# A change to a kernel

A Trainium2 kernel in Tile. Each change is traced through the code before it is run; then its result is given, and at the end why.

## The inputs

From the reference program:

~~~python
D_MODEL = 1024
BATCH = 1
SEQ = 1024
DEPTH = 1
DEC_BATCH = 1
DEC_SEQ = 2048
PAST_LEN = 128
N_META = 16
GRID_W = 64
EPS = 1e-6
NEG = -1e30
NA_HEADS = 8
NA_HEAD_DIM = 64
NA_WIDTH = NA_HEADS * NA_HEAD_DIM
NA_WIN_ROWS = 8
NA_WIN_COLS = 16
NA_QBLOCK = 16
NA_KCOLS = 32
ML_HEADS = 4
ML_HEAD_DIM = 128
ML_WIDTH = ML_HEADS * ML_HEAD_DIM
ML_CHUNK = 64
ML_CONV = 3
SPLITS = (NA_WIDTH, NA_WIDTH, NA_WIDTH, NA_WIDTH, 2 * ML_WIDTH, ML_WIDTH, ML_WIDTH, ML_WIDTH, 4 * ML_HEADS, 2 * D_MODEL)
N_IN = sum(SPLITS)
SPLIT_IDX = tuple(int(s) for s in np.cumsum(SPLITS)[:-1])
GATE_OFF = 4 * NA_WIDTH + 5 * ML_WIDTH
kernel_name = 'hybrid_na_mlstm_encoder'
_drawn_inputs = setup_inputs
def setup_inputs(seed: int = 0) -> dict:
    key = jax.random.key(seed)
    ks = jax.random.split(key, 16)
    f32 = jnp.float32
    nrm = jax.random.normal
    x_prompt = nrm(ks[0], (BATCH, SEQ, D_MODEL), f32)
    x_sample = nrm(ks[1], (DEC_BATCH, DEC_SEQ, D_MODEL), f32)
    meta_tokens = nrm(ks[2], (N_META, D_MODEL), f32)
    g_pre = 1.0 + 0.02 * nrm(ks[3], (DEPTH, D_MODEL), f32)
    w_in = nrm(ks[4], (DEPTH, D_MODEL, N_IN), f32) * (D_MODEL ** -0.5)
    b_in = 0.02 * nrm(ks[5], (DEPTH, N_IN), f32)
    fb = jnp.linspace(3.0, 6.0, ML_HEADS, dtype=f32)
    b_in = b_in.at[:, GATE_OFF + ML_HEADS:GATE_OFF + 2 * ML_HEADS].add(fb)
    b_in = b_in.at[:, GATE_OFF + 3 * ML_HEADS:GATE_OFF + 4 * ML_HEADS].add(fb)
    na_rpb = 0.1 * nrm(ks[6], (DEPTH, NA_HEADS, 2 * NA_WIN_ROWS - 1, 2 * NA_WIN_COLS - 1), f32)
    ml_conv_w = nrm(ks[7], (DEPTH, ML_CONV, 2 * ML_WIDTH), f32) * (ML_CONV ** -0.5)
    ml_head_g = 1.0 + 0.02 * nrm(ks[8], (DEPTH, ML_WIDTH), f32)
    w_a = nrm(ks[9], (DEPTH, NA_WIDTH, D_MODEL), f32) * (NA_WIDTH ** -0.5)
    w_b = nrm(ks[10], (DEPTH, ML_WIDTH, D_MODEL), f32) * (ML_WIDTH ** -0.5)
    w_out = nrm(ks[11], (DEPTH, D_MODEL, D_MODEL), f32) * (D_MODEL ** -0.5)
    g_post = 1.0 + 0.02 * nrm(ks[12], (DEPTH, D_MODEL), f32)
    return {'x_prompt': x_prompt, 'x_sample': x_sample, 'meta_tokens': meta_tokens, 'g_pre': g_pre,
            'w_in': w_in, 'b_in': b_in, 'na_rpb': na_rpb, 'ml_conv_w': ml_conv_w, 'ml_head_g': ml_head_g,
            'w_a': w_a, 'w_b': w_b, 'w_out': w_out, 'g_post': g_post}
def setup_inputs(seed=0):
    import zlib
    import numpy as np
    out = dict(_drawn_inputs(seed))
    spreads = {}
    factors = {'na_rpb': 17.943, 'ml_head_g': 13.156, 'g_post': 12.096}
    for name, (base, spread) in spreads.items():
        noise = np.random.default_rng([zlib.crc32(name.encode()), seed]).standard_normal(out[name].shape)
        drawn = base * np.exp(spread * noise) if base else spread * noise
        out[name] = __import__('jax').numpy.asarray(drawn.astype(out[name].dtype))
    for name, factor in factors.items():
        out[name] = (out[name] * factor).astype(out[name].dtype)
    return out
~~~

## The kernel

This version passes the check below. Parts that the changes do not touch are left out, as marked.

~~~python
from collections import deque
from contextlib import ExitStack
import numpy as np
import concourse.bass as bass
import concourse.tile as tile
from concourse import mybir
F32 = mybir.dt.float32
F32R = mybir.dt.float32r
I32 = mybir.dt.int32
AF = mybir.ActivationFunctionType
ALU = mybir.AluOpType
PSUM = bass.MemoryType.PSUM
DRAM = bass.MemoryType.DRAM
P = 128
TCARGS = dict(schedule_with_timeline_sim=True)
D = 1024
KT = D // P
NM = 16
NIN = 6672
TP, TS = 1024, 2048
SEQLEN = (TP, TS)
EPS = 1e-6
NEG = -(2.0 ** 100)
BIG = 1e30
C_NQ, C_NK, C_NV, C_NZ = 0, 512, 1024, 1536
C_MQ, C_MK, C_MV, C_MZ, C_MO, C_GA, C_GB = 2048, 2560, 3072, 3584, 4096, 4624, 5648
NB_FM = 52
RPB_BASE, RPB_W = 4 * 32 + 16, 15 * 32 + 16
HALF = 528
WU = 264
CB = 2
BL = CB * P
LO_DVE = (0, 1)
BANKS = dict(pj=3, tr=2, sc=1, sm=2)
FIRST = (("S", ((0, 0, (C_NQ, C_NZ, C_GA, C_GA + 512, C_GA + 1024, C_GA + 1536)),
                (1, 0, (C_MQ, C_MK, C_NQ, C_NK, C_NZ)), (1, 1024, (C_MQ, C_MK, C_NQ, C_NK, C_NZ)))),)
PLAN = ((0, 0, "akt"),) + FIRST + ((1, 0, "Gt"), (1, 1024, "Gth"), (1, 0, "h"), ("f", 0, 0), ("f", 0, 1), ("f", 1, 0), ("f", 1, 1), ("f", 1, 2), ("f", 1, 3))
STEPS = (("ml", 0, (), 0.5), ("na", 0, (0, 1), 0.88), ("ml", 1, (), 0.5), ("na", 1, (0, 1, 2, 3), 0.58))
KC0 = (0, 8, 24, 40)
KCN = (24, 32, 32, 24)
OFFC = (15, 7, 7, 7)
S_K = 0.5 * 128 ** -0.5
MAGIC = float(0x5F3759DF)
FM_COLS = [c + P * j for c in (C_NQ, C_NK, C_NZ, C_MQ, C_MK) for j in range(4)] + [C_GA + P * j for j in range(16)]
TM_COLS = [(C_NV, 256), (C_NV + 256, 256), (C_MV, 256), (C_MV + 256, 256), (C_MZ, 256), (C_MZ + 256, 256), (C_MO, WU), (C_MO + WU, WU)]
def _weight_units():
    return ([("i", x, P) for x in FM_COLS] + [("t", *c, a) for c in TM_COLS for a in range(2)]
            + [("m", f, P) for f in range(KT)] + [("o", c, a) for c in range(4) for a in range(2)])
def _row_types(R):
    out = []
    for t in range(R // 8):
        if t == 0:
            out.append((0, 0, 11))
        elif t == R // 8 - 1:
            out.append((2, R - 12, 12))
        else:
            out.append((1, 8 * t - 4, 15))
    return out
def _consts():
    onehot = np.zeros((64, 4, 8, 16), np.float32)
    for cb in range(4):
        for ic in range(16):
            c0 = min(max(cb * 16 + ic - 8, 0), 48)
            onehot[c0, cb, :, ic] = 1.0
    for ir in range(8):
        onehot[49 + ir, :, ir, :] = 1.0
    masks = np.zeros((3, 64, 16, 64), np.float32)
    R = 32
    for typ, tl in ((0, 0), (1, 1), (2, R // 8 - 1)):
        _, lo, n = _row_types(R)[tl]
        slots = list(range(lo, lo + n))
        slots = [None] + slots if typ == 2 else slots + [None]
        for si, row in enumerate(slots):
# ... lines 74 to 80 left out
            for ir in range(8):
                r0 = min(max(tl * 8 + ir - 4, 0), R - 8)
                if row is not None and not r0 <= row < r0 + 8:
                    masks[typ, 49 + ir, si] = NEG
# ... lines 85 to 88 left out
    trimask = np.where(np.stack([le, ge]), 0.0, -BIG).astype(np.float32)
    return dict(
        onehot=onehot.reshape(64, 512),
        masks=masks.reshape(3, 64, 1024),
# ... lines 93 to 96 left out
def _bc(ap, off, n, parts=P):
    return bass.AP(tensor=ap.tensor, offset=ap.offset + off, ap=[[0, parts], [1, n]])
NBW = 4
C512, C256 = 0.235, 0.12
A_NA, A_D, A_A, A_G = 1.1, 1.63, 1.82, 1.3
class K:
    def __init__(self, tc, ins, outs):
        self.tc, self.nc = tc, tc.nc
        self.xs = []
        self.i, self.o = ins, outs
        self.wreq, self.wraw, self.wrdy, self.wout = deque(), deque(), deque(), 0
        self.wseen, self.wkept, self.xkept = set(), {}, {}
        self.rwait = {}
        self.xput, self.turn, self.last, self.turns = deque(), 0, None, False
        self.need = False
        self.bg, self.XF, self.XS, self.sb, self.staged = deque(), {}, {}, {}, deque()
        self.hold, self.early = deque(), True
    def rsqrt8(self, pool, v, shape):
        nc = self.nc
        y = pool.tile(shape, F32, name="nwy", bufs=2)
        t = pool.tile(shape, F32, name="nwt", bufs=2)
        nc.vector.tensor_scalar(y.bitcast(I32), v.bitcast(I32), 1, None, op0=ALU.logical_shift_right)
        nc.vector.tensor_scalar(y.bitcast(I32), y.bitcast(I32), -1.0, MAGIC, op0=ALU.mult, op1=ALU.add)
        for n in range(3):
            nc.vector.scalar_tensor_tensor(t, y, 0.25 ** n, y, op0=ALU.mult, op1=ALU.mult)
            nc.vector.tensor_tensor(t, t, v, op=ALU.mult)
            nc.vector.scalar_tensor_tensor(y, t, 3.0, y, op0=ALU.subtract, op1=ALU.mult)
        return y
    def behind(self, *ins):
        for x in ins:
            self.tc.keep_in_program_order(x)
    def psum(self, tag, shape):
        return self.pp.tile(shape, F32, name=tag, tag=tag, bufs=BANKS[tag])
    def mm3(self, out, ah, al, bh, bl, start=True, stop=True, **more):
        mm = self.nc.tensor.matmul
        mm(out, ah, bh, start=start, stop=False, **more)
        mm(out, ah, bl, start=False, stop=False, **more)
        mm(out, al, bh, start=False, stop=stop, **more)
    def setup(self, ctx):
        tc, nc, i = self.tc, self.nc, self.i
        self.cp = cp = ctx.enter_context(tc.tile_pool(name="cp", bufs=1))
        self.dp = dp = ctx.enter_context(tc.tile_pool(name="dp", bufs=1, space=DRAM))
        self.pp = ctx.enter_context(tc.tile_pool(name="pp", bufs=2, space=PSUM))
        self.ident = cp.tile([P, P], F32, name="ident")
        nc.sync.dma_start(self.ident, i["eye"])
        warm = cp.tile([P, 1], F32, name="warm")
        nc.gpsimd.memset(warm, 0.0)
        nc.scalar.activation(warm, warm, AF.Square)
        self.ones = cp.tile([P, P], F32, name="ones")
# ... lines 146 to 148 left out
        for _ in range(4):
            nc.tensor.matmul(p, self.ones, o, start=True, stop=True)
    def gain(self, name):
        g = self.wp.tile([P, D], F32, name="gain", bufs=1)
        self.nc.sync.dma_start(g, _bc(self.i[name], 0, D))
        return g
    def setup2(self):
        nc, i, cp, dp = self.nc, self.i, self.cp, self.dp
        self.bfm = cp.tile([P, NB_FM], F32, name="bfm")
        nc.sync.dma_start(self.bfm, i["b_fm"])
        self.bfh = cp.tile([P, NB_FM], F32, name="bfh")
        nc.vector.tensor_scalar(self.bfh, self.bfm, 0.5, None, op0=ALU.mult)
        self.cw = cp.tile([P, 24], F32, name="cw")
# ... lines 162 to 164 left out
        self.hg = cp.tile([P, 4], F32, name="hg")
        nc.sync.dma_start(self.hg, i["head_g"])
        nc.vector.tensor_scalar(self.hg, self.hg, -0.125, None, op0=ALU.mult)
        t = lambda n, s: dp.tile(s, F32, name=n)
# ... lines 169 to 185 left out
    def wload(self, most=2):
        while self.wreq and sum(x[1] is not None for x in self.wraw) < most:
            key, src, nk, w = self.wreq.popleft()
            raw = None
            if key[0] == "s":
                raw = self.sload(*key[1:])
            elif key not in self.wseen:
                self.wseen.add(key)
                raw = self.wrp[0].tile([P, 4 * WU], F32, name="wraw", bufs=self.wrp[1])
                self.nc.sync.dma_start(raw[:, :nk * w], src)
            self.wraw.append((key, raw, nk, w))
    def wpump(self, most=NBW, parts=1, copy=None):
        nc, wp = self.nc, self.wp
        self.wload()
        while self.wraw and self.wout < most:
            key, raw, nk, w = self.wraw.popleft()
            n = nk * w
            hi = wp.tile([P, 4 * WU], F32R, name="whi", bufs=NBW)
            lo = wp.tile([P, 4 * WU], F32R, name="wlo", bufs=NBW)
# ... lines 205 to 211 left out
            else:
# ... lines 213 to 220 left out
                for x, part in ((hi, "h"), (lo, "l")):
                    d = self.dp.tile([P, n], F32, name=f"w{part}{len(self.wkept)}")
# ... lines 223 to 229 left out
    def wflush(self, most=99):
        for _ in range(min(most, len(self.hold))):
            d, x = self.hold.popleft()
            self.nc.sync.dma_start(d[:, :], x)
    def wtake(self, n):
        self.wpump()
        return [self.wrdy.popleft() for _ in range(n)]
    def wdone(self, n=1):
        self.wout -= n
        self.wpump()
    def rsum(self, xs, res, first=None):
        nc, wp = self.nc, self.wp
        ss = wp.tile([P, 5], F32, name="ss", bufs=2)
        nc.gpsimd.memset(ss, 1.0)
        todo = list(enumerate(xs))
        if first:
            todo.insert(0, (len(xs), first))
        for q, (xr, n) in todo:
            junk = wp.tile([P, D], mybir.dt.bfloat16, name="xsq", tag="thT", bufs=1)
            nc.scalar.activation(junk[:n], xr[:n], AF.Square, accum_out=ss[:n, q:q + 1])
            yield
        m = len(todo)
        nc.vector.tensor_scalar(ss[:, :m], ss[:, :m], 1.0 / D, EPS, op0=ALU.mult, op1=ALU.add)
        res.append(self.rsqrt8(wp, ss[:, :m], [P, m]))
        yield
    def rdiag(self, r, xr):
        dg = xr[:, :512].rearrange("p (q t) -> p q t", q=4)
        for q in range(4):
            if q % 2:
                self.nc.scalar.activation(dg[:, q], self.ident, AF.Copy, scale=r[:, q:q + 1])
            else:
                self.nc.vector.tensor_scalar(dg[:, q], self.ident, r[:, q:q + 1], None, op0=ALU.mult)
        return dg.rearrange("p q t -> p (q t)")
    def rrows(self, dg, out, tag):
        p = self.psum(tag, [P, 512])
        self.nc.tensor.matmul(p, self.ones, dg, start=True, stop=True)
        self.nc.scalar.activation(out, p, AF.Copy)
    def xparts(self):
        while self.xput:
            self.nc.sync.dma_start(*self.xput.popleft())
        return [self.wp.tile([P, KT, HALF], F32R, name=n, bufs=2) for n in ("xh", "xl")]
    def xsplit(self, x, xt, e, base, gpre):
        nc = self.nc
        for k in (2 * e, 2 * e + 1):
            g, v = gpre[:, k:k + 1], xt[:, k % 2]
            h = x[0][:, k, base:base + v.shape[1]]
            nc.scalar.activation(h, v, AF.Copy, scale=g)
            nc.vector.scalar_tensor_tensor(x[1][:, k, base:base + v.shape[1]], v, g, h.bitcast(F32), op0=ALU.mult, op1=ALU.subtract)
    def tokens(self, s, t0, js, pool, n):
        src = self.i["x_prompt" if s == 0 else "x_sample"]
        out = []
        for j in js:
            xr = pool.tile([P, D], F32, name="xr", bufs=n)
            self.nc.sync.dma_start(xr, src[t0 + P * j:t0 + P * (j + 1), :])
            out.append((xr, P))
        return out
    def xtload(self, s, t0, e, pool, n):
        xt = pool.tile([P, 2, 512], F32, name="xt", tag="xr", bufs=n)
        self.nc.sync.dma_start(xt, self.i["xt"][2 * s + t0 // 512, e].rearrange("p (k t) -> p k t", k=2))
        return xt
    def opening(self, xp):
        nc, wp, cp = self.nc, self.wp, self.cp
        self.gpre = cp.tile([P, KT], F32, name="gpre")
        nc.sync.dma_start(self.gpre, self.i["g_pre"])
        nc.vector.tensor_scalar(self.gpre, self.gpre, -0.125, None, op0=ALU.mult)
        xm = cp.tile([P, KT, NM], F32, name="xm")
# ... lines 296 to 300 left out
        mt = xp.tile([P, D], F32, name="xr", bufs=9)
# ... lines 302 to 323 left out
        for _ in self.rsum(toks, res, (mt, NM)):
            pass
        self.rc = cp.tile([P, 9], F32, name="rc")
        self.rr = wp.tile([P, 2, 512], F32, name="rr", tag="gain", bufs=1)
        self.rm = cp.tile([P, NM], F32, name="rm")
        dt = wp.tile([P, HALF], F32, name="dt", tag="thT", bufs=1)
# ... lines 330 to 335 left out
        def rows():
            self.rrows(dg, self.rr[:, 0], "sm")
            p = self.psum("sm", [P, 512])
            nc.tensor.matmul(p[:, :NM], self.ones[:NM], dm, start=True, stop=True)
            nc.scalar.activation(self.rm, p[:, :NM], AF.Copy)
        self.rwait[0, 0] = rows
    def build_half(self, s, t0, res):
        nc, wp = self.nc, self.wp
        if (s, t0) in self.xkept:
# ... lines 345 to 347 left out
            for name, part in zip(("xh", "xl"), self.xkept[s, t0]):
                x.append(wp.tile([P, KT, HALF], F32R, name=name, bufs=2))
# ... lines 350 to 352 left out
            res.append(tuple(x))
            return
        if (s, t0) in self.XF:
            xts = [self.xfload(self.XF[s, t0], e) for e in range(4)]
# ... lines 357 to 365 left out
            self.xkeep(s, t0, x)
            return
        if s == 0:
            xts = self.xnext or [self.xtload(s, t0, e, wp, 4) for e in range(4)]
# ... lines 370 to 375 left out
            if not self.done:
                p = self.psum("sm", [P, 512])
                nc.tensor.matmul(p[:, :KT], self.ident, g, start=True, stop=True)
                g = self.cp.tile([P, KT], F32, name="gx")
# ... lines 380 to 392 left out
            def rows():
                self.rrows(dg, self.rr[:, 1], "sm")
                self.xp.close()
            self.rwait[s, t0] = rows
        else:
# ... lines 398 to 403 left out
            rr = wp.tile([P, 512], F32, name="rx", tag="thT", bufs=1)
# ... lines 405 to 421 left out
    def xkeep(self, s, t0, x):
        where = [j for j, g in enumerate(PLAN) if g[:2] == (s, t0 // 1024 * 1024)]
        self.XF.pop((s, t0), None)
        if where[-1] - where[0] >= len(where):
            self.xkept[s, t0] = []
            for x, part in zip(x, "hl"):
                d = self.dp.tile([P, KT, 512], F32, name=f"x{part}{s}_{t0}")
                self.xput.extend((d[:, k, :], x[:, k, :512].bitcast(F32)) for k in range(KT))
                self.xkept[s, t0].append(d)
    def beside(self):
        self.turn += 1
        if self.bg and self.turn % 2 == 0:
            if next(self.bg[0], "end") == "end":
                self.bg.popleft()
        if self.xput and self.turn % 2:
            self.nc.sync.dma_start(*self.xput.popleft())
    def fm_evac(self, col, s, t0, meta, chunks, ps):
# ... lines 439 to 441 left out
        st = wp.tile([P, HALF], F32, name="st", bufs=4)
        m = NM if meta else 0
        n = 512 + m
        for (c0, c1), p in zip(chunks, ps):
# ... lines 446 to 454 left out
            elif C_NZ <= col < C_MQ:
                zb = wp.tile([P, HALF], F32, name="st", bufs=4)
# ... lines 457 to 476 left out
        if meta and C_NK <= col < C_NV:
            km = wp.tile([P, 64], F32, name="km", bufs=1)
# ... lines 479 to 482 left out
    def fm_half(self, col, w, x, s, t0, meta, done=None, tags=None, late=None):
# ... lines 484 to 489 left out
        ps = [self.psum(next(tags), [P, 512]) for _ in chunks] if tags else []
        nq = len(chunks)
        step = 2 if nq == 1 else 4
        order = [(q, k) for q in range(nq) for k in range(KT)] if tags is None else [(q, k) for k in range(KT) for q in range(nq)]
        for j, (q, k) in enumerate(order):
            c0, c1 = chunks[q]
            if q == len(ps):
                ps.append(self.psum("pj", [P, 512]))
            self.mm3(ps[q][:, :c1 - c0], w[0][:, k, :], w[1][:, k, :], x[0][:, k, c0:c1], x[1][:, k, c0:c1],
                     start=k == 0, stop=k == KT - 1)
            if j == len(order) - 1:
                if done:
                    done()
# ... lines 503 to 509 left out
    def tm_unit(self, col, halves, wd):
        nc, wp = self.nc, self.wp
        ws = self.wtake(2)
        bb = wp.tile([P, WU], F32, name="bb", bufs=2)
        nc.sync.dma_start(bb[:, :wd], _bc(self.i["b_in"], col, wd))
        todo = []
        for x, s, t0, meta in halves:
            base = NM if meta else 0
            todo += [(x, s, base + 2 * P * j, P, 2, t0 + 2 * P * j) for j in range(2)]
            if meta and not (C_MZ <= col < C_GA - wd):
                todo.append((x, s, 0, NM, 1, None))
        for j, (x, s, c, n, cnt, tok) in enumerate(todo):
            st = wp.tile([P, 2, WU], F32, name="stT", bufs=4)
            for a in range(cnt):
# ... lines 524 to 526 left out
                for k in range(KT):
# ... lines 528 to 532 left out
                    if k == 3:
                        if j == len(todo) - 1 and a == cnt - 1:
                            self.wdone()
                        yield 12 * C256
                if j == len(todo) - 1 and a == cnt - 1:
                    self.wdone()
                if s == 0:
# ... lines 540 to 546 left out
    def tm_store(self, col, wd, s, n, cnt, tok, st):
        nc, wp = self.nc, self.wp
        def rows(d, c0, c1, lo):
            return d[lo:lo + n * cnt, c0:c1].rearrange("(a p) c -> p a c", p=n)
        f = col % 512
        if C_MZ <= col < C_MO:
            th = wp.tile([P, 2, WU], F32, name="thT", bufs=1)
# ... lines 554 to 556 left out
        elif col >= C_MO:
            c0 = col - C_MO
            no = min(wd, 512 - c0)
            if wd > no:
                g = wd - no
# ... lines 562 to 585 left out
    def prebuild(self, s, t0):
        nc, wp, dp = self.nc, self.wp, self.dp
        rr = self.rr
        if s:
            rr = wp.tile([P, 2, 512], F32, name="rr", tag="gain", bufs=1)
# ... lines 591 to 599 left out
        for c in range(2):
            self.XF[s, t0 + 512 * c] = dp.tile([P, KT, 512], F32, name=f"xf{s}_{t0 + 512 * c}")
        xf = [self.XF[s, t0 + 512 * c] for c in range(2)]
        xs = self.XS[s, t0] = [dp.tile([P, 4, 512], F32, name=f"xs{s}_{t0}_{j}") for j in range(4)]
        for e in range(2):
# ... lines 605 to 616 left out
            s1 = self.s0.tile([P, 2, 512], F32, name="s1", bufs=1)
# ... lines 618 to 629 left out
    def xfload(self, d, e):
        xt = self.wp.tile([P, 2, 512], F32, name="xt", tag="xr", bufs=4)
        self.nc.sync.dma_start(xt, d[:, 2 * e:2 * e + 2, :])
        return xt
    SORDER = (1, 6, 5, 2, 7, 4, 3)
    def sstage(self, s, t0, u):
        a1, a2 = self.XF[s, t0], self.XF[s, t0 + 512]
        s1, s2, s3, s4 = self.XS[s, t0]
        d, e = {1: (a1, 0), 2: (a1, 2), 3: (s4, 0), 4: (a2, 2), 5: (s1, 0), 6: (s2, 0), 7: (s3, 0)}[u]
        self.staged.append([self.xfload(d, e), self.xfload(d, e + 1)])
    def sfactor(self, u):
        nc = self.nc
        xh, xl = self.sf[u]
        for j, x in enumerate(self.staged.popleft()):
            h = xh[:, 2 * j:2 * j + 2]
            self.behind(nc.scalar.activation(h, x, AF.Copy))
            self.behind(nc.vector.tensor_tensor(xl[:, 2 * j:2 * j + 2], x, h.bitcast(F32), op=ALU.subtract))
    def sbegin(self, s, t0):
# ... lines 648 to 653 left out
        r = [self.s0.tile([P, KT, 512], F32R, name=n) for n in ("r0h", "r0l")]
        q = [self.s0.tile([P, 4, 512], F32R, name=n) for n in ("r1h", "r1l")]
# ... lines 656 to 664 left out
    def sorder(self, visits):
        n = sum(len(v[2]) for v in visits)
        out = [(0, u) for u in (1, 6, 5, 2, 7)]
        for m in range(1, n):
            out += [(m, 1), (m - 1, 4), (m - 1, 3), (m, 6), (m, 5), (m, 2), (m, 7)]
        return out + [(n - 1, 4), (n - 1, 3)]
    def sload(self, n, u):
        c = self.sdq[n][2]
        u0 = self.unit["i", c, P]
        b = self.sb.setdefault(n, {})
        def get(i, j, pool, name, tag, bufs):
            x = pool.tile([P, 4 * WU], F32, name=name, tag=tag, bufs=bufs) if tag == "wraw" else pool.tile([P, 2 * 512], F32, name=name, tag=tag, bufs=bufs)
            x = x[:, :1024].rearrange("p (a c) -> p a c", a=2)
            for a in range(2):
                self.nc.sync.dma_start(x[:, a], self.i["wu"][u0 + j + 2 * a, :, 512 * i:512 * i + 512])
            b[i, j] = x
# ... lines 681 to 685 left out
        elif u == 2:
            get(1, 0, self.s0, "b21", "b21", 1)
        return True
    def ssum(self, n, u):
        b, sub = self.sb[n], lambda *x: self.behind(self.nc.vector.tensor_tensor(*x, op=ALU.subtract))
        if u == 6:
            sub(b[0, 0], b[0, 1], b[0, 0])
            b["t"] = self.s0.tile([P, 2, 512], F32, name="t2", bufs=1)
            sub(b["t"], b[1, 1], b[0, 0])
        elif u == 7:
            sub(b[0, 1], b[1, 1], b[0, 1])
        elif u == 4:
            sub(b["t"], b[1, 0], b["t"])
        return {1: b[0, 0], 6: b.get("t"), 5: b[0, 0], 2: b.get((1, 0)), 7: b[0, 1], 4: b.get("t"), 3: b.get((1, 1))}[u]
    def scol(self, col):
        bi = (col // P) if col < 4608 else 36 + (col - 4624) // P
        return self.bfm[:, bi:bi + 1]
    def sout(self, col, s, t, st):
        if C_MQ <= col < C_MV:
            dst, lo = (self.MQ if col < C_MK else self.MK)[s][(col % 512) // P], NM + t
        elif col >= C_GA:
            dst, lo = self.GT[s][(col - C_GA) // P], t
        else:
            dst, lo = (self.NQ, self.NK, None, self.NZ)[col // 512][s][(col % 512) // P], t
        self.nc.sync.dma_start(dst[:, lo:lo + 512], st[:, :512])
    def ssnap(self, p, col):
        x = self.wp.tile([P, 2, WU], F32, name="sn", tag="stT", bufs=4).rearrange("p a c -> p (a c)")[:, :512]
        self.nc.scalar.activation(x, p, AF.Identity, bias=self.scol(col))
        return x
    def sadd(self, p, x, col, s, t):
        nc = self.nc
        st = self.wp.tile([P, HALF], F32, name="st", bufs=4)
        o = st[:, :512]
        if col < C_NK:
            v = lambda y: y.rearrange("p (r b c) -> p r b c", r=8, b=4)
            nc.vector.tensor_tensor(o.rearrange("p (b r c) -> p r b c", r=8, b=4), v(p), v(x), op=ALU.add)
        else:
            nc.vector.tensor_tensor(o, p, x, op=ALU.add)
        if C_NZ <= col < C_MQ:
            th = self.wp.tile([P, HALF], F32, name="st", bufs=4)[:, :512]
            nc.scalar.activation(th, o, AF.Tanh, scale=0.5)
            nc.vector.scalar_tensor_tensor(o, th, 1.0, o, op0=ALU.add, op1=ALU.mult)
        elif col >= C_GA:
            nc.scalar.activation(o, o, AF.Tanh, scale=0.5)
        self.sout(col, s, t, st)
    def sdirect(self, p, col, s, t):
        nc = self.nc
        st = self.wp.tile([P, HALF], F32, name="st", bufs=4)
# ... lines 734 to 736 left out
        b = self.scol(col)
        if col < C_NK:
            nc.scalar.activation(o.rearrange("p (b r c) -> p r b c", r=8, b=4), p.rearrange("p (r b c) -> p r b c", r=8, b=4),
                                 AF.Identity, bias=b)
        elif C_NZ <= col < C_MQ:
            th = self.wp.tile([P, HALF], F32, name="st", bufs=4)[:, :512]
            nc.scalar.activation(th, p, AF.Tanh, bias=bh, scale=0.5)
            nc.scalar.activation(o, p, AF.Identity, bias=b)
            nc.vector.scalar_tensor_tensor(o, th, 1.0, o, op0=ALU.add, op1=ALU.mult)
        elif col >= C_GA:
            nc.scalar.activation(o, p, AF.Tanh, bias=bh, scale=0.5)
        else:
# ... lines 749 to 751 left out
        s, t0, c, _ = self.sdq[n]
# ... lines 753 to 770 left out
    def sstream(self, visits, nxt):
        nc = self.nc
        x = [self.wp.tile([P, KT, HALF], F32R, name=n, bufs=2) for n in ("xh", "xl")]
# ... lines 774 to 776 left out
        self.sq = {}
        ends = [j == len(self.sdq) - 1 or self.sdq[j + 1][3] != self.sdq[j][3] for j in range(len(self.sdq))]
        after = None
        seen = 0
        for n, u in self.sorder(visits):
            s, t0, c, v = self.sdq[n]
            if u == 1:
                q = self.sq[n] = dict(done=set())
                for a in range(2):
                    q["C", a] = self.psum(("pj", "pj", "pj", "sc")[(2 * n + a) % 4], [P, 512])
                if n == 0 and len(visits) > 1:
                    self.bg.append(self.prebuild(*visits[1][:2]))
                if ends[n]:
                    while self.bg:
                        if next(self.bg[0], "end") == "end":
                            self.bg.popleft()
                    if v + 1 < len(visits):
                        for w in (1, 6):
                            self.sstage(*visits[v + 1][:2], w)
# ... lines 796 to 813 left out
            if ends[n]:
                if v + 1 < len(visits):
                    if u == 3 and v + 2 < len(visits):
                        self.bg.append(self.prebuild(*visits[v + 2][:2]))
                    vs, vt = visits[v + 1][:2]
# ... lines 819 to 825 left out
        for _ in after:
# ... lines 827 to 829 left out
    def layout(self, cols):
        tiles = lambda *x: [c + P * j for c in x for j in range(4)]
        fm = dict(a=tiles(C_MQ, C_MK), k=tiles(C_NK), q=tiles(C_NQ), z=tiles(C_NZ), G=tiles(C_GA, C_GA + 512), h=tiles(C_GA + 1024, C_GA + 1536), t=[])
        tm = dict(t=[(C_MO, WU), (C_MO + WU, WU)] + [(c, 256) for c in (C_MV, C_MV + 256, C_MZ, C_MZ + 256, C_NV, C_NV + 256)])
        f, t = sum((fm[c] for c in cols), []), sum((tm.get(c, []) for c in cols), [])
        jobs = [("fm", f[j:j + 4]) for j in range(0, len(f), 4)]
        return jobs[:1] + [("tm", c) for c in t] + jobs[1:]
    def requests(self):
        self.unit = unit = {k: j for j, k in enumerate(_weight_units())}
        for item in PLAN:
            if item[0] == "S":
                for n, u in self.sorder(item[1]):
                    self.wreq.append((("s", n, u), None, KT, P))
                continue
            s, t0, cols = item
            if s == "f":
                keys = [("m", f, P) for f in range(KT)] + [("o", c, a) for c in range(4) for a in range(2)]
            else:
                keys = []
                for kind, c in self.layout(cols):
                    keys += [("i", x, P) for x in c] if kind == "fm" else [("t", *c, a) for a in range(2)]
            for k in keys:
                nk, w = (KT, P) if k[0] in "im" else (4, k[2] if k[0] == "t" else 256)
                self.wreq.append((k, self.i["wu"][unit[k], :, :nk * w], nk, w))
    def spread(self, gen, chunks, until=None):
        steps = 22 if until is None else 12
        def side(last=False):
            nonlocal acc, over
            acc += steps / chunks
            while not over and (acc >= 1.0 or last):
                acc -= 1.0
                x = next(gen, "end")
                over = x == "end" or (until is not None and x == until)
                if x == "wait":
                    break
        acc, over = 0.0, False
        return side
    def group(self, s, t0, meta, cols, reuse, nxt):
        todo = [(s, t0, meta), (s, t0 + 512, False)]
        jobs = self.layout(cols)
        nb = None
        for j, (kind, c) in enumerate(jobs):
            if j == 1 and s == 0:
                self.sx = ExitStack()
                self.s0 = self.sx.enter_context(self.tc.tile_pool(name="s0", bufs=1, side="right", reuse_waits="tile"))
                self.bg.append(self.prebuild(0, 0))
            if kind == "tm":
                for cost in self.tm_unit(c[0], [(x,) + h for x, h in zip(self.xs, todo)], c[1]):
                    yield cost
                    self.beside()
                if s and jobs[j + 1][0] != "tm":
                    self.done |= {(c, s, t0) for c in "mn"}
                continue
            ws = self.wtake(len(c))
            last = j == len(jobs) - 1
            for hf in range(2):
                side = None
# ... lines 887 to 930 left out
    def twice(self, out, d, r0, c0):
        for a in (0, 64):
            self.nc.sync.dma_start(out[a:a + 64], d[r0:r0 + 64, c0:c0 + out.shape[1]])
    def na(self, s, rts):
        tc, nc, i = self.tc, self.nc, self.i
        rows = _row_types(SEQLEN[s] // 64)
        with tc.tile_pool(name=f"na{s}{rts[0]}", bufs=1, side="right", reuse_waits="tile") as np_:
            self.qB = [np_.tile([P, 4, P], F32R, name=f"qB{j}") for j in range(2)]
            self.kx = [np_.tile([P, 16, 64], F32R, name=f"kx{j}") for j in range(2)]
            self.gts = [np_.tile([P, 17, 48], F32, name=f"gt{j}") for j in range(2)]
# ... lines 941 to 945 left out
            heads = [(rt, pr, hh) for rt in rts for pr in range(4) for hh in range(2)]
            n = len(heads)
            prep = self.na_prep(np_, s, rows, heads, 0)
            for k in range(6):
# ... lines 950 to 955 left out
            ready = {}
            for u in range(len(units) + 3):
                if u < len(units):
                    j, cb = units[u]
                    if cb == 0:
# ... lines 961 to 967 left out
                yield A_NA
                if u < len(units):
                    self.na_scale(np_, ready[u])
                    if cb:
                        next(prep, None)
                yield A_NA
                if 2 <= u <= len(units) + 1:
                    self.na_turn(np_, ready[u - 2], rows)
                    if u < len(units) and cb >= 2:
                        next(prep, None)
                yield A_NA
# ... lines 979 to 981 left out
    def na_bias(self, rows, heads, j):
        rt, pr, hh = heads[j]
        typ, _, nr = rows[rt]
        g0 = (5, 1, 0)[typ]
        a, b = max(g0, 1), min(g0 + nr + 1, 16)
        self.nc.sync.dma_start(self.gts[j % 2][:, a:b, :], self.i["rpb"][2 * pr + hh, :, a - 1:b - 1, :])
    def na_prep(self, np_, s, rows, heads, j):
# ... lines 989 to 993 left out
        qr = np_.tile([P, 512], F32, name="qr", bufs=1)
        stk = np_.tile([P, 4, P], F32R, name="stk", bufs=2)
# ... lines 996 to 998 left out
        kr = np_.tile([P, 16, 64], F32, name="kr", bufs=1)
        kd = np_.tile([P, 16, 64], F32R, name="kd", bufs=2)
# ... lines 1001 to 1004 left out
        if hh == 0:
            self.vr = np_.tile([P, 8, P], F32, name="vr", bufs=1)
# ... lines 1007 to 1010 left out
            self.zt = np_.tile([P, 512], F32, name="zt", bufs=2)
            nc.sync.dma_start(self.zt, self.NZ[s][pr][:, rt * 512:(rt + 1) * 512])
            self.yg = np_.tile([P, 512], F32, name="yg", bufs=2)
# ... lines 1014 to 1025 left out
        vt = np_.tile([P, 8, 2, 64], F32R, name="vt", bufs=2)
# ... lines 1027 to 1032 left out
    def na_scores(self, np_, unit, rows):
# ... lines 1034 to 1036 left out
        typ, _, nr = rows[rt]
# ... lines 1038 to 1045 left out
        pr_ = np_.tile([P, 512], F32, name="prb", bufs=3)
        mx = np_.tile([P, 1], F32, name="mx", bufs=4)
        nc.vector.tensor_tensor_reduce(
            out=so, in0=so, in1=gt[:, g0:g0 + ns, c0:c0 + kn],
            op0=ALU.add, op1=ALU.min, scale=-1.0, scalar=3.0e38, accum_out=mx)
        sm = np_.tile([P, 1], F32, name="sm", bufs=4)
        nc.scalar.activation(pr_[:, :N].rearrange("p (b a c) -> p b a c", b=nb, c=8),
# ... lines 1053 to 1055 left out
    def na_scale(self, np_, unit):
        nc = self.nc
        pr_, sm, N, _ = unit[3]
        nc.vector.reciprocal(sm, sm)
        nc.vector.tensor_scalar(pr_[:, :N], pr_[:, :N], sm, None, op0=ALU.mult)
    def na_turn(self, np_, unit, rows):
        nc = self.nc
        pr_, _, N, nb = unit[3]
        ks = N // nb
        pt = self.psum("tr", [P, 4, P])
        for ch in range(nb):
            nc.tensor.transpose(pt[:ks, ch, :], pr_[:, ch * ks:(ch + 1) * ks], self.ident)
        pts = np_.tile([P, 4, 2, P], F32R, name="pts", bufs=2)
        nc.scalar.activation(pts[:ks, :nb, 0, :], pt[:ks, :nb], AF.Copy)
        nc.vector.tensor_tensor(pts[:ks, :nb, 1, :], pt[:ks, :nb], pts[:ks, :nb, 0, :].bitcast(F32), op=ALU.subtract)
        unit[4] = pts
    def na_out(self, np_, unit, s):
        nc = self.nc
        (stk, qb, kd, vt, yg, zt), (rt, pr, hh), cb, (_, _, N, nb), pts = unit[:5]
# ... lines 1075 to 1084 left out
        if hh and cb == 3:
            nc.vector.tensor_tensor(yg, yg, zt, op=ALU.mult)
            nc.sync.dma_start(self.YA[s][rt][pr][:, :], yg)
            self.done.add(("na", s, rt, pr))
    def ml_gates(self, s, keep, mp, res):
        nc = self.nc
        T = SEQLEN[s]
        NC_ = 1 + T // P
        NR = 4 * NC_
        t = lambda n, sh, dt=F32, bufs=1: mp.tile(sh, dt, name=n, bufs=bufs)
        kt = lambda n: keep.tile([P, NC_, 4], F32, name=n, bufs=1)
# ... lines 1096 to 1107 left out
        for d in range(2):
            nc.scalar.activation(e[:, d], gv[:, d, 1], AF.Abs)
            nc.vector.tensor_scalar(lf[:, d], gv[:, d, 1], 0.0, None, op0=ALU.min)
        nc.scalar.activation(fl(e), fl(e), AF.Exp, scale=-1.0)
        ln = t("g_ln", [P, 2, NC_, 4])
# ... lines 1113 to 1122 left out
        def one(d):
# ... lines 1124 to 1138 left out
            rv = (lambda x: x) if d == 0 else (lambda x: x[:, ::-1])
            nc.vector.tensor_tensor_scan(out=rv(cm), data0=rv(aR), data1=rv(aR), initial=-3.0e38, op0=ALU.max, op1=ALU.max)
            end = P - 1 if d == 0 else 0
            pg = self.psum("sm", [P, 512])
# ... lines 1143 to 1154 left out
            for h in range(4):
                w = slice(h, NR, 4)
                nc.vector.tensor_tensor_scan(out=rv(me[:, w]), data0=rv(rg[:, w]), data1=rv(ra[:, w]), initial=0.0,
                                             op0=ALU.add, op1=ALU.max)
            if d == 0:
                nc.vector.tensor_copy(mpv[:, 4:], me[:, :NR - 4])
# ... lines 1161 to 1167 left out
            uR = t("g_uR", [NR, P], bufs=2)
            nc.vector.tensor_scalar(uR, cm, mpc, -1.0, op0=ALU.max, op1=ALU.mult)
            nc.sync.dma_start(self.UD[s][d][:, :], uR)
            uend = t("g_ue", [NR, 1], bufs=2)
# ... lines 1172 to 1203 left out
    def conv_load(self, mp, src, c0, n, T):
        nc = self.nc
        L = NM + T
        raw = mp.tile([P, BL + 2], F32, name="raw", bufs=3)
        a, b = max(c0 - 1, 0), min(c0 + n + 1, L)
        if a > c0 - 1:
            nc.gpsimd.memset(raw[:, 0:1], 0.0)
        if b < c0 + n + 1:
            nc.gpsimd.memset(raw[:, n + 1:n + 2], 0.0)
        nc.sync.dma_start(raw[:, a - c0 + 1:b - c0 + 1], src[:, a:b])
        return raw
    def conv(self, mp, raw, h, is_k, n):
        nc = self.nc
        w0 = (12 if is_k else 0) + 3 * h
        w = [self.cw[:, w0 + j:w0 + j + 1] for j in range(3)]
        c = mp.tile([P, BL], F32, name="cv", bufs=1)
        nc.scalar.activation(c[:, :n], raw[:, 0:n], AF.Copy, scale=w[0])
        yield
        for j in (1, 2):
            nc.vector.scalar_tensor_tensor(c[:, :n], raw[:, j:j + n], w[j], c[:, :n], op0=ALU.mult, op1=ALU.add)
        th = mp.tile([P, BL], F32, name="th", bufs=1)
        nc.scalar.activation(th[:, :n], c[:, :n], AF.Tanh, scale=0.5 / (S_K if is_k else 0.5))
        yield th, c
    def ml(self, s):
        tc, nc = self.tc, self.nc
        T = SEQLEN[s]
        NB = T // BL
        with tc.tile_pool(name=f"mg{s}", bufs=1, side="right", reuse_waits="tile") as keep:
            with tc.tile_pool(name=f"mt{s}", bufs=1, side="right", reuse_waits="tile") as mp:
                self.tri = keep.tile([P, 2, P], F32, name="tri")
                nc.sync.dma_start(self.tri, self.i["tri"])
                self.trim = keep.tile([P, 2, CB, P], F32, name="trim")
# ... lines 1236 to 1239 left out
            with tc.tile_pool(name=f"ml{s}", bufs=1, side="right", reuse_waits="tile") as mp:
                self.vas = [mp.tile([P, CB, 130], F32, name=f"va{j}") for j in range(3)]
# ... lines 1242 to 1245 left out
                def step():
                    for x in tuple(norms):
                        if next(x, "end") == "end":
                            norms.remove(x)
# ... lines 1250 to 1262 left out
    def vload(self, mp, s, h, tok, np_, nch):
        nc = self.nc
        va = self.vas[0]
        self.vas = self.vas[1:] + [va]
        nc.sync.dma_start(va[:np_, :nch, 0:P],
                          self.MV[s][tok:tok + np_ * nch, h * P:(h + 1) * P].rearrange("(c p) f -> p c f", p=np_))
        return va
    def ml_states(self, mp, s, h, g, NB, sts):
        nc = self.nc
        seq = [(BL, NM + b * BL) for b in range(NB - 1, -1, -1)] + [(NM, 0)]
        N = len(seq)
        raws, vas, convs, kfs, vws = {}, {}, {}, {}, {}
        def load(i):
            if i < N:
                n, c0 = seq[i]
                raws[i] = self.conv_load(mp, self.MK[s][h], c0, n, SEQLEN[s])
                vas[i] = self.vload(mp, s, h, c0, min(n, P), max(1, n // P))
        def conv_a(i):
            if i < N:
                convs[i] = self.conv(mp, raws.pop(i), h, True, seq[i][0])
                next(convs[i])
        def conv_b(i):
            if i < N:
                n, c0 = seq[i]
                th, c = next(convs.pop(i))
                kf = mp.tile([P, BL], F32, name="kf", bufs=3)
                nc.vector.scalar_tensor_tensor(kf[:, :n], th[:, :n], 1.0, c[:, :n], op0=ALU.add, op1=ALU.mult)
                if c0:
                    nc.sync.dma_start(self.KF[s][h][:, c0 - NM:c0 - NM + n], kf[:, :n])
                kfs[i] = kf
        def vsplit(i):
            if i < N:
# ... lines 1295 to 1297 left out
                vwh = mp.tile([P, CB, 2, 130], F32R, name="vwh", tag="bh", bufs=2)
                vwl = mp.tile([P, CB, 2, 130], F32R, name="vwl", tag="bl", bufs=2)
# ... lines 1300 to 1315 left out
        for i in range(N):
# ... lines 1317 to 1323 left out
            kth = mp.tile([P, CB, P], F32R, name="kth", tag="kh", bufs=2)
            ktl = mp.tile([P, CB, P], F32R, name="ktl", tag="kl", bufs=2)
# ... lines 1326 to 1340 left out
            if b == NB - 1:
                sts[b] = mp.tile([P, CB, 260], F32, name="st", bufs=NB)
                nc.gpsimd.memset(sts[b][:, CB - 1, 130:260], 0.0)
            if b:
                sts[b - 1] = mp.tile([P, CB, 260], F32, name="st", bufs=NB)
# ... lines 1346 to 1356 left out
    def ml_outputs(self, mp, s, h, g, NB, sts, norms):
# ... lines 1358 to 1360 left out
        def load(b):
            if b < NB:
                t0 = b * BL
                raws[b] = self.conv_load(mp, self.MQ[s][h], NM + t0, BL, SEQLEN[s])
                kfs[b] = kf = mp.tile([P, BL], F32, name="kf", bufs=3)
# ... lines 1366 to 1368 left out
                for d in range(2):
                    um = mp.tile([P, CB, P], F32, name="um", bufs=4)
# ... lines 1371 to 1374 left out
        def gates(b):
            if b % 2:
                tzs[b // 2] = [mp.tile([P, 4, P], F32, name=n, tag="tz", bufs=2) for n in ("tog", "szg")]
                for x, d in zip(tzs[b // 2], (self.TO, self.SZ)):
                    nc.sync.dma_start(x, d[s][(b - 1) * BL:(b + 1) * BL, h * P:(h + 1) * P].rearrange("(c p) f -> p c f", p=P))
        def conv_a(b):
            if b < NB:
                convs[b] = self.conv(mp, raws.pop(b), h, False, BL)
                next(convs[b])
        def conv_b(b):
            if b < NB:
                convs[b] = next(convs[b])
        def conv_c(b):
            if b < NB:
                th, c = convs.pop(b)
                nc.vector.scalar_tensor_tensor(c, th, 1.0, c, op0=ALU.add, op1=ALU.mult)
                qx = mp.tile([P, CB, 2, P], F32R, name="qx", bufs=2)
                cv = c.rearrange("p (j t) -> p j t", j=CB)
                nc.scalar.activation(qx[:, :, 0], cv, AF.Copy)
                nc.vector.tensor_tensor(qx[:, :, 1], cv, qx[:, :, 0].bitcast(F32), op=ALU.subtract)
                qs[b] = qx
        def kv(b):
            if b < NB:
                kf = kfs.pop(b)
                kh = mp.tile([P, CB, P], F32R, name="kh", tag="kh", bufs=2)
                kl = mp.tile([P, CB, P], F32R, name="kl", tag="kl", bufs=2)
                nc.scalar.activation(f2(kh), kf, AF.Copy)
                nc.vector.tensor_tensor(f2(kl), kf, f2(kh).bitcast(F32), op=ALU.subtract)
                kss[b] = kh, kl
        def decay(b, d):
            if b < NB:
                um = ums[b][d]
                nc.vector.tensor_tensor(um, um, self.trim[:, d], op=ALU.add)
                for j in range(CB):
                    nc.scalar.activation(um[:, j], um[:, j], AF.Exp, bias=g[d]["a"][:, 1 + b * CB + j, h:h + 1])
        def state(b):
            if b < NB:
                va = vas.pop(b)
                vh = mp.tile([P, CB, 130], F32R, name="vh", bufs=1)
                vl = mp.tile([P, CB, 130], F32R, name="vl", bufs=1)
# ... lines 1415 to 1423 left out
                cch = mp.tile([P, CB, 260], F32R, name="cch", bufs=1)
                ccl = mp.tile([P, CB, 260], F32R, name="ccl", bufs=1)
# ... lines 1426 to 1428 left out
        def scores(b):
            (kh, kl), qx = kss.pop(b), qs[b]
            s0 = self.psum("sc", [P, CB, 2, P])
            for j in range(CB):
                nc.tensor.matmul(s0[:, j].rearrange("p a t -> p (a t)"), kh[:, j, :], qx[:, j].rearrange("p a t -> p (a t)"),
                                 start=True, stop=False)
                nc.tensor.matmul(s0[:, j, 0], kl[:, j, :], qx[:, j, 0], start=False, stop=True)
            ss = mp.tile([P, CB, P], F32, name="ss", bufs=1)
            nc.scalar.activation(ss, s0[:, :, 1], AF.Copy)
            nc.vector.tensor_tensor(ss, ss, s0[:, :, 0], op=ALU.add)
            shs[b] = ss
        def weigh(b):
            ss = shs[b]
            sh = mp.tile([P, 2, CB, P], F32R, name="sh", tag="bh", bufs=2)
            sl = mp.tile([P, 2, CB, P], F32R, name="sl", tag="bl", bufs=2)
            for d in range(2):
                um = ums[b][d]
                nc.vector.tensor_tensor(um, um, ss, op=ALU.mult)
                nc.scalar.activation(sh[:, d], um, AF.Copy)
                nc.vector.tensor_tensor(sl[:, d], um, sh[:, d].bitcast(F32), op=ALU.subtract)
            shs[b] = sh, sl
        def back(b, j):
# ... lines 1451 to 1456 left out
            if j == 0:
                nums[b] = mp.tile([P, CB, 2, 130], F32, name="num", bufs=1)
# ... lines 1459 to 1466 left out
        def finish(b):
# ... lines 1468 to 1470 left out
            den = mp.tile([P, CB, 2], F32, name="den", bufs=2)
# ... lines 1472 to 1476 left out
            if not a:
                hbs[q] = mp.tile([P, 2 * CB, P], F32, name="hb", bufs=2)
# ... lines 1479 to 1527 left out
    def ml_norm(self, mp, s, h, q, hb, tz):
# ... lines 1529 to 1531 left out
        bs = mp.tile([P, 4, 6], F32, name="bs", bufs=1)
        mv = mp.tile([P, 4, 2], F32, name="mv", bufs=1)
# ... lines 1534 to 1544 left out
        for _ in range(12):
# ... lines 1546 to 1551 left out
    def yload(self, s, b):
        nc, fp, n = self.nc, self.wp, 512
        yh = fp.tile([P, KT, n], F32R, name="yh", tag="xh", bufs=2)
        yl = fp.tile([P, KT, n], F32R, name="yl", tag="xl", bufs=2)
# ... lines 1556 to 1558 left out
        def load(k):
            nc.sync.dma_start(yl[:, k].bitcast(F32), self.YA[s][b][k][:, :] if k < 4 else self.YB[s][k - 4][:, b * n:(b + 1) * n])
            todo.append((k, step + 7))
        def low(k):
            nc.vector.tensor_tensor(yl[:, k], yl[:, k].bitcast(F32), yh[:, k].bitcast(F32), op=ALU.subtract)
            self.yk.add(k)
# ... lines 1565 to 1580 left out
    def ystart(self, s, b):
        self.ygen = self.yload(s, b)
        return self.ygen
    def final(self, s, b, nxt):
# ... lines 1585 to 1589 left out
        _, yh, yl = self.y
        mh = fp.tile([P, KT, n], F32R, name="mh", tag="xh", bufs=2)
        ml = fp.tile([P, KT, n], F32R, name="mlo", tag="xl", bufs=2)
        tgs = {}
        def gates(ft):
            if ft < KT:
                tgs[ft] = []
                for br in (1, 0):
                    tg = fp.tile([P, n], F32, name="tg", tag=("st", "stT")[br], bufs=4)
                    nc.sync.dma_start(tg, self.GT[s][8 * br + ft][:, t0:t0 + n])
                    tgs[ft].insert(0, tg)
# ... lines 1601 to 1631 left out
        yt = [fp.tile([P, D], F32, name="yo", tag="xr", bufs=4) for _ in range(4)]
        ssq = fp.tile([P, 4, 4], F32, name="ssq", bufs=2)
        sqj = fp.tile([P, 256], mybir.dt.bfloat16, name="sqj", tag="thT", bufs=1)
# ... lines 1635 to 1638 left out
        if not nxt:
            self.last = []
            for tt in range(4):
                x = [fp.tile([P, 512], F32, name="xres", tag="st", bufs=4) for _ in range(2)] if tt < 2 else \
                    fp.tile([P, 4 * WU], F32, name="xres", tag="wraw", bufs=2)[:, :D].rearrange("p (a c) -> p a c", a=2)
# ... lines 1644 to 1647 left out
        def prods(p, tt, ws, k0, k1):
            o = p[:, :256]
            xs = slice(tt * P, tt * P + P)
            for k in range(k0, k1):
                wh, wl = ws[k // 4][0][:, k % 4, :], ws[k // 4][1][:, k % 4, :]
                nc.tensor.matmul(o, mh[:, k, xs], wh, start=k == 0, stop=False)
                nc.tensor.matmul(o, mh[:, k, xs], wl, start=False, stop=False)
                nc.tensor.matmul(o, ml[:, k, xs], wh, start=False, stop=k == KT - 1)
# ... lines 1656 to 1704 left out
    def final_out(self, s, t0, yt, ssq, a, b):
# ... lines 1706 to 1708 left out
        def load(tt):
            if tt < b:
                xr.append(fp.tile([P, 4 * WU], F32, name="xres", tag="wraw", bufs=2)[:, :D])
                nc.sync.dma_start(xr[-1], src[t0 + tt * P:t0 + tt * P + P, :])
# ... lines 1713 to 1716 left out
        sv = fp.tile([P, 4], F32, name="sv", bufs=2)
# ... lines 1718 to 1733 left out
    def dense(self, ctx):
        tc, nc = self.tc, self.nc
        self.wp = ctx.enter_context(tc.tile_pool(name="wp", bufs=1, reuse_waits="tile"))
# ... lines 1737 to 1739 left out
        xp = self.xp.enter_context(tc.tile_pool(name="xp", bufs=1, side="right", reuse_waits="tile"))
# ... lines 1741 to 1744 left out
        for j, item in enumerate(PLAN):
# ... lines 1746 to 1762 left out
            if not self.done:
                z = self.wp.tile([P, 64], F32, name="km", bufs=1)
# ... lines 1765 to 1798 left out
def build(tc, ins, outs):
    engines = {mybir.EngineType.PE}
    with ExitStack() as ctx, tc.manual_schedule(engines=engines):
        K(tc, ins, outs).run(ctx)
# ... lines 1803 to 1836 left out
def kernel(**inputs):
    import concourse.bacc as bacc
    from concourse.bass_utils import run_bass_kernel_spmd
    nc = bacc.Bacc("TRN2", target_bir_lowering=False, num_devices=1, dynamic_dma_scratch_size=2048)
    arrays = _layout(inputs)
    ins = {k: nc.dram_tensor(k, v.shape, mybir.dt.from_np(v.dtype), kind="ExternalInput").ap() for k, v in arrays.items()}
    outs = [nc.dram_tensor(f"out{j}", (n, D), F32, kind="ExternalOutput").ap() for j, n in enumerate((TP, TS))]
    with tile.TileContext(nc, **TCARGS) as tc:
        build(tc, ins, outs)
    r = run_bass_kernel_spmd(nc, [arrays], core_ids=[0])
    got = r.results[0]
    return got["out0"].reshape(1, TP, D), got["out1"].reshape(1, TS, D)
~~~

## The check

Each version is built for the chip and then run in the instruction-level simulator with its race detector on. The run must end, and the outputs must be finite and agree with the reference within bounds. A version can fail by a data race, a semaphore race, a deadlock, NaN or inf, wrong values, a read of memory that it has not written, or a refusal by the build. The simulator fills memory that was never written with NaN and refuses most reads of bytes that still belong to an earlier tile. Tile gives a tile its slot at its first write; tiles of one tag take their slots in the order in which the code first writes them, while other ready work may be reordered; a deadlock over slots is found when the kernel is built.

## Change 1, to the kernel above

~~~diff
--- before.py
+++ after.py
@@ -33,9 +33,9 @@
 LO_DVE = (0, 1)
 BANKS = dict(pj=3, tr=2, sc=1, sm=2)
 FIRST = (("S", ((0, 0, (C_NQ, C_NZ, C_GA, C_GA + 512, C_GA + 1024, C_GA + 1536)),
-                (1, 0, (C_MQ, C_MK, C_NQ, C_NK, C_NZ)), (1, 1024, (C_MQ, C_MK, C_NQ, C_NK, C_NZ)))),)
-PLAN = ((0, 0, "akt"),) + FIRST + ((1, 0, "Gt"), (1, 1024, "Gth"), (1, 0, "h"), ("f", 0, 0), ("f", 0, 1), ("f", 1, 0), ("f", 1, 1), ("f", 1, 2), ("f", 1, 3))
-STEPS = (("ml", 0, (), 0.5), ("na", 0, (0, 1), 0.88), ("ml", 1, (), 0.5), ("na", 1, (0, 1, 2, 3), 0.58))
+                (1, 0, (C_MQ, C_MK, C_NQ, C_NK, C_NZ)))),)
+PLAN = ((0, 0, "akt"),) + FIRST + ((1, 0, "Gt"), (1, 1024, "akqztGh"), (1, 0, "h"), ("f", 0, 0), ("f", 0, 1), ("f", 1, 0), ("f", 1, 1), ("f", 1, 2), ("f", 1, 3))
+STEPS = (("ml", 0, (), 0.5), ("na", 0, (0, 1), 0.92), ("ml", 1, (), 0.61), ("na", 1, (0, 1, 2, 3), 0.74))
 KC0 = (0, 8, 24, 40)
 KCN = (24, 32, 32, 24)
 OFFC = (15, 7, 7, 7)
@@ -833,7 +833,8 @@
         tm = dict(t=[(C_MO, WU), (C_MO + WU, WU)] + [(c, 256) for c in (C_MV, C_MV + 256, C_MZ, C_MZ + 256, C_NV, C_NV + 256)])
         f, t = sum((fm[c] for c in cols), []), sum((tm.get(c, []) for c in cols), [])
         jobs = [("fm", f[j:j + 4]) for j in range(0, len(f), 4)]
-        return jobs[:1] + [("tm", c) for c in t] + jobs[1:]
+        a = max(1, min(sum(c[0] < C_GA for _, c in jobs), len(jobs) - 1))
+        return jobs[:a] + [("tm", c) for c in t] + jobs[a:]
     def requests(self):
         self.unit = unit = {k: j for j, k in enumerate(_weight_units())}
         for item in PLAN:
~~~

### Trace

1. The diff by hunk.
   - `FIRST`: visit (1, 1024) leaves the "S" list, which now has two visits.
   - `PLAN`: item 3 becomes (1, 1024, "akqztGh").
   - `STEPS`: the last numbers become 0.92, 0.61 and 0.74.
   - `layout`: `jobs[:1]` becomes `jobs[:a]`. This affects weight order and the place of the tm units. Tags touched include `pj`, `whi`, `wlo`, `st`, `stT`, `xh`, `xl`, and the DRAM tensors touched include MQ, MK, NQ, NK and NZ.

2. `layout` by hand.
   - "akt": f has 8+4 = 12 tiles, so 3 jobs, all with c[0] < 4624. a = max(1, min(3, 2)) = 2, and the order is fm, fm, 8 tm, fm.
   - "Gt": 2 jobs, none below C_GA. a = max(1, min(0, 1)) = 1, as before.
   - "akqztGh": 8+4+4+4+8+8 = 36 tiles, 9 jobs, 5 below C_GA, so a = 5: five fm, 8 tm, four fm.
   - "h": 2 jobs, a = 1, and t is empty.
   - The `fm` dict is concatenated in cols order and every letter is a multiple of 4 tiles, so no job straddles C_GA.

3. Does `jobs[j + 1][0]` in `group` run off the end? For item 3 the last tm is j = 12 of 17 entries, and `min(..., len(jobs) - 1)` always leaves one fm job after the tm block. The index is in range.

4. Do weight requests still match the takes? `requests` iterates `self.layout(cols)` and `group` does too, with `wtake(len(c))` for fm and `wtake(2)` for tm. Requests for S come from `self.sorder(item[1])`, the same tuple as the visits. Four entries per fm job fit NBW = 4. The queues agree.

5. Do the a and k keys, first seen in item 0, find a saved copy in item 3? `key not in self.wseen` skips the raw load the second time, so `wkept` must hold it. q and z are new keys and take the raw path. The lines that fill `wkept[key]` are within lines 213 to 229, mostly left out. The t keys already travel this route from item 0 to items 2 and 3. The a and k keys have `nk * w` = 1024, as the G keys, seen first in item 2 and again in item 3, also have. No conflict is visible.

6. `if j == 1 and s == 0` opens pool `s0` and queues `prebuild(0, 0)`. Entry 1 is now an fm job. `xp`, also on the right side, is closed by `rows` in `rwait[0, 512]`. The call to it is in left-out lines, but entry 0 already runs both halves before j = 1 in either version. The generator then advances through `beside`, which the eight tm units still call. It reads `self.rr` (tag `gain`), written by the `rows` in `rwait[0, 0]` and in `rwait[0, 512]`. The drain before `sbegin` is left out.

7. `sstream` with two visits: n = 0 queues `prebuild(*visits[1][:2])` under `len(visits) > 1`. Visit 0 has 6 entries and visit 1 has 5. At the end of visit 0, v + 1 = 1 < 2 stages units 1 and 6; v + 2 < 2 is false. At the end of visit 1 both tests are false. `sorder` runs over 11 (c) items instead of 16, and its tail (n-1, 4), (n-1, 3) is unchanged. No index exceeds the list.

8. Who supplies x for (1, 1024)? Only `prebuild` fills `XF[s, t0]`, and it no longer visits (1, 1024). `build_half(1, 1024)` and (1, 1536) therefore miss `xkept` and `XF`, and s is 1, so the final `else` runs. It takes `rx` with tag `thT`, and its body is mostly left out. `xtload` would index `2 * s + t0 // 512` = 4 and 5, and `tokens` would slice 1024..2047 of 2048. Both are in range. Slot order on the four `xr` slots cannot be traced; a fault there would be a deadlock at build.

9. `xkeep`: positions for (1, 1024) are [3], and 3 - 3 >= 1 is false, so nothing is kept. For (1, 0) they are [2, 4], and 2 >= 2 keeps it for item 4. Both are as before.

10. Could `ml(1)` or `na(1)` read MQ or NQ columns 1024.. before they are written? These are now stored by `fm_evac` in item 3, during recurrent work. Gating is through `self.done`; the fm marks and `run` are left out. Had work been traced ahead of the writes, NaN would follow. The ("na", ...) and "mn" marks show readiness kept per (s, t0), which suits the move. The `STEPS` numbers look like pacing only, though their reader is unseen.

11. Precision: a plain three-product `mm3` replaces seven-product sums for one visit, which does not worsen values. The PSUM tags stay within 3+2+1+2 = 8 banks.

12. Weighing: every printed line is consistent. The riskiest new access is the fallback path of `build_half`, unseen in its middle, then the readiness of (1, 1024) columns. What closes the order of weights is the shared `self.layout(cols)`. The forecast is a pass, with deadlock as the main remainder.

Verdict before the run: it passes the check (chance of passing: 77 in 100).

### Result

The version passed the check.

## Why change 1 passed

A near version produced NaN or inf:

~~~text
NonfiniteError: mk10_199 has 32896 nan elements, 100%
~~~

From that version to this one:

~~~diff
--- before.py
+++ after.py
@@ -834,5 +834,6 @@
         f, t = sum((fm[c] for c in cols), []), sum((tm.get(c, []) for c in cols), [])
         jobs = [("fm", f[j:j + 4]) for j in range(0, len(f), 4)]
-        return jobs[:1] + [("tm", c) for c in t] + jobs[1:]
+        a = max(1, min(sum(c[0] < C_GA for _, c in jobs), len(jobs) - 1))
+        return jobs[:a] + [("tm", c) for c in t] + jobs[a:]
     def requests(self):
         self.unit = unit = {k: j for j, k in enumerate(_weight_units())}
~~~

The weak point is when `ml(1)` may start. `group` marks stream 1 ready after the last tm unit: `if s and jobs[j + 1][0] != "tm":` then `self.done |= {(c, s, t0) for c in "mn"}`. The rule, from the code, is that every MQ, MK, NQ, NK and NZ tile of that (s, t0) must be written before this mark.

Formerly the "S" visit wrote them before the item "Gth". With "akqztGh" they are fm jobs of the same item, so their place relative to the tm block matters. `jobs[:1]` puts only the four MQ tiles before it; MK, NK, NQ and NZ come after the mark. The near version did that, and its message names `mk10_199`, likely MK of stream 1, head 0. `ml_states` starts with the last block: c0 = 16 + 7·256 = 1808, and `conv_load` reads columns 1807 to 2063. That is 257 columns by 128 partitions, 32896 elements, the message's count, all NaN because nothing had written them.

Now `return jobs[:a] + [("tm", c) for c in t] + jobs[a:]` has a = 5. All five jobs with `c[0] < C_GA` precede the eight tm units, and only the four gate jobs follow the mark. How `run` reads the mark is left out; the message confirms the effect.

The trace in hindsight. Step 10 asked the deciding question but did not close it. It said "the fm marks and `run` are left out" and rested on "which suits the move", though the mark that decides is printed in the tm branch of `group`, and step 2's a = 5 puts it behind all five jobs. Step 10 also misread the ("na", ...) mark: `self.done.add(("na", s, rt, pr))` is kept per row tile and head pair and marks an output; only the "mn" marks are kept per (s, t0). Step 12 credited the shared `self.layout(cols)`, which keeps weights in order but not readiness; the near version shared it as well.

Step 3, "always leaves one fm job", is false in general: with one job, a = max(1, min(1, 0)) = 1 and none is left. No item of `PLAN` with "t" has one job.

Steps 5, 6, 8 and 10 leaned on left-out lines. The pass settles the doubts over `build_half`'s fallback and slots, and over early reads, in the simulator; the chip was not run.

To carry over. When stores move into a job list that also sets a readiness mark, find the line that sets the mark and check that each job writing the guarded tensors comes before it.
